# A change to a kernel

A Trainium2 kernel in raw Bass. Each change is traced through the code before it is run; then its result is given, and at the end why.

## The inputs

From the reference program:

~~~python
D_MODEL = 1024
BATCH = 1
SEQ = 256
DEPTH = 2
MEM_LEN = 256
ATTN_HEADS = 8
ATTN_WIDTH = D_MODEL // 2
ATTN_HEAD_DIM = ATTN_WIDTH // ATTN_HEADS
POOL_GROUPS = 4
POOL_WIDTH = D_MODEL // 4
POOL_GROUP_DIM = POOL_WIDTH // POOL_GROUPS
POOL_WINDOWS = (2, 4, 8, 16)
CONV_GROUPS = 4
CONV_WIDTH = D_MODEL // 4
CONV_K = 3
MIX_WIDTH = ATTN_WIDTH + POOL_WIDTH + CONV_WIDTH
IN_SPLIT_WIDTHS = (ATTN_WIDTH, ATTN_WIDTH, ATTN_WIDTH, POOL_WIDTH, CONV_WIDTH, CONV_WIDTH, CONV_WIDTH)
IN_PROJ_WIDTH = sum(IN_SPLIT_WIDTHS)
DILATED_BRANCHES = ((128, 1), (512, 4), (2048, 16))
MAX_WINDOW = 2048
Q_BLOCK = 128
NEG_INF = -1e30
REL_BUCKETS = 32
REL_MAX_DIST = 128
XATTN_HEADS = 4
XATTN_HEAD_DIM = 128
XATTN_WIDTH = XATTN_HEADS * XATTN_HEAD_DIM
D_FF_DENSE = 2816
N_EXPERTS = 8
TOP_K = 2
D_FF_EXPERT = 3584
N_DENSE = (DEPTH + 1) // 2
N_MOE = DEPTH // 2
EPS = 1e-6
kernel_name = "hybrid_dilated_pool_conv_moe_trunk"
_drawn_inputs = setup_inputs
def setup_inputs(seed: int = 0) -> dict:
    key = jax.random.key(seed)
    ks = jax.random.split(key, 24)
    f32 = jnp.float32
    def w(k, shape, fan_in):
        return jax.random.normal(k, shape, f32) * (fan_in ** -0.5)
    def gain(k, shape):
        return 1.0 + 0.02 * jax.random.normal(k, shape, f32)
    return {
        "x": jax.random.normal(ks[0], (BATCH, SEQ, D_MODEL), f32),
        "mem": jax.random.normal(ks[1], (BATCH, MEM_LEN, D_MODEL), f32),
        "rel_bias": 0.5 * jax.random.normal(ks[2], (REL_BUCKETS, ATTN_HEADS), f32),
        "mem_norm_g": gain(ks[3], (D_MODEL,)),
        "mix_norm_g": gain(ks[4], (DEPTH, D_MODEL)),
        "w_in": w(ks[5], (DEPTH, D_MODEL, IN_PROJ_WIDTH), D_MODEL),
        "conv_w": w(ks[6], (DEPTH, CONV_K, CONV_WIDTH), CONV_K),
        "pool_w": w(ks[7], (DEPTH, POOL_GROUPS, POOL_GROUP_DIM, POOL_GROUP_DIM), POOL_GROUP_DIM),
        "pool_scale": gain(ks[8], (DEPTH, POOL_WIDTH)) + 0.1 * jax.random.normal(ks[9], (DEPTH, POOL_WIDTH), f32),
        "w_out": w(ks[10], (DEPTH, MIX_WIDTH, D_MODEL), MIX_WIDTH),
        "xattn_norm_g": gain(ks[11], (DEPTH, D_MODEL)),
        "wq_x": w(ks[12], (DEPTH, D_MODEL, XATTN_WIDTH), D_MODEL),
        "wkv_x": w(ks[13], (DEPTH, D_MODEL, 2 * XATTN_WIDTH), D_MODEL),
        "wo_x": w(ks[14], (DEPTH, XATTN_WIDTH, D_MODEL), XATTN_WIDTH),
        "ffn_norm_g": gain(ks[15], (DEPTH, D_MODEL)),
        "w13_dense": w(ks[16], (N_DENSE, D_MODEL, 2 * D_FF_DENSE), D_MODEL),
        "w2_dense": w(ks[17], (N_DENSE, D_FF_DENSE, D_MODEL), D_FF_DENSE),
        "router_w": w(ks[18], (N_MOE, D_MODEL, N_EXPERTS), D_MODEL),
        "w13_moe": w(ks[19], (N_MOE, N_EXPERTS, D_MODEL, 2 * D_FF_EXPERT), D_MODEL),
        "w2_moe": w(ks[20], (N_MOE, N_EXPERTS, D_FF_EXPERT, D_MODEL), D_FF_EXPERT),
        "final_norm_g": gain(ks[21], (D_MODEL,)),
    }
def setup_inputs(seed=0):
    import zlib
    import numpy as np
    out = dict(_drawn_inputs(seed))
    spreads = {}
    factors = {'mem_norm_g': 4.799, 'xattn_norm_g': 8.0, 'final_norm_g': 7.555, 'ffn_norm_g': 3.043}
    for name, (base, spread) in spreads.items():
        noise = np.random.default_rng([zlib.crc32(name.encode()), seed]).standard_normal(out[name].shape)
        drawn = base * np.exp(spread * noise) if base else spread * noise
        out[name] = __import__('jax').numpy.asarray(drawn.astype(out[name].dtype))
    for name, factor in factors.items():
        out[name] = (out[name] * factor).astype(out[name].dtype)
    return out
~~~

## The kernel

This version passes the check below. Parts that the changes do not touch are left out, as marked.

~~~python
from contextlib import ExitStack
import numpy as np
import concourse.bass as bass
from concourse import mybir
F32, F32R, I32, BF16 = mybir.dt.float32, mybir.dt.float32r, mybir.dt.int32, mybir.dt.bfloat16
ACT = mybir.ActivationFunctionType
ALU = mybir.AluOpType
AX = mybir.AxisListType
P = 128
D = 1024
KD = D // P
T = 256
NT = T // P
DEPTH = 2
# ... lines 15 to 25 left out
FE = 3584
NE = 8
OVER = 3
ITEMS = NE + OVER
FT = 512
UNIT = 2048
RAW = 6
SPLIT = 3
LAYER_UNITS = 24
DENSE_UNITS = 36
ITEM_UNITS = 6 * (FE // FT)
DENSE_STEPS = FD // FT
ITEM_STEPS = FE // FT
MOE_BASE = DEPTH * LAYER_UNITS + DENSE_UNITS
# ... lines 40 to 67 left out
class Chain:
    def __init__(self, eng, sem):
        self.eng, self.sem, self.base, self.n = eng, sem, 0, 0
# ... lines 71 to 74 left out
    def wait(self):
        self.eng.wait_ge(self.sem, self.base + self.n)
    def link(self, ins):
        self.step(ins)
        self.wait()
    def restart(self, base):
# ... lines 81 to 89 stand in the diff
    with ExitStack() as ctx:
        _build(nc, io, ctx)
def _build(nc, io, ctx):
    def sb(name, shape, dt=F32):
        return ctx.enter_context(nc.sbuf_tensor(name, shape, dt))
    sems = {}
    def sem(name):
        if name not in sems:
# ... lines 98 to 105 stand in the diff
    xT_lo = sb("xT_lo", [P, KD, T], F32R)
    memT_hi = sb("memT_hi", [P, KD, T], F32R)
    memT_lo = sb("memT_lo", [P, KD, T], F32R)
    yT_hi = sb("yT_hi", [P, KD, T], F32R)
    yT_lo = sb("yT_lo", [P, KD, T], F32R)
    g_row = sb("g_row", [P, D])
    bias = sb("bias", [P, HEADS, T])
    qk = sb("qk", [P, 2, PAIRS, T])
# ... lines 114 to 150 left out
    first = sb("first", [P, OVER + 1])
# ... lines 152 to 154 left out
    S = prob[:, 0, 0:NT * P].rearrange("p (t r) -> p t r", t=NT)
    Sg = prob[:, 1, 0:NT * P].rearrange("p (t r) -> p t r", t=NT)
    SgT = probT[:, 0, 0:NT * P].rearrange("p (t r) -> p t r", t=NT)
    bank = [ctx.enter_context(nc.psum_tensor(f"bank{i}", [P, 512], F32)) for i in range(8)]
    skew = nc.dram_tensor("skew", [HEADS, P, SKEW_W], F32, kind="Internal")
    ident = mats[:, 0, :]
    before = mats[:, 1, :]
# ... lines 162 to 171 left out
    y_sb = qk_flat[:, 1024:2048]
    xgT_hi = yT_hi[:, 4:8, :].rearrange("p k t -> p (k t)").rearrange("p (k r) -> p k r", k=KD)
    xgT_lo = yT_lo[:, 4:8, :].rearrange("p k t -> p (k t)").rearrange("p (k r) -> p k r", k=KD)
    bias_flat = bias[:, :, :].rearrange("p h c -> p (h c)")
    def skew_stage(h):
        if h < 5:
            return bias_flat[:, h * SKEW_W:(h + 1) * SKEW_W]
# ... lines 179 to 187 stand in the diff
    @block.sync
    def _(sp):
        def load(st, u, src, width=UNIT):
            hold(sp, "raw_free", st.upto(u))
            dst = raw[:, u % RAW, 0:width]
            n = src.shape[-1]
            sp.dma_start(dst.rearrange("p (k c) -> p k c", c=n), src).then_inc(sem(f"raw{u % RAW}"), 16)
        def rows(w, k0, kn, c0, cn):
            return w.rearrange("(k p) c -> p k c", p=P)[:, k0:k0 + kn, c0:c0 + cn] if isinstance(c0, int) \
# ... lines 197 to 200 left out
        def down_units(st, u, w, j, half=False):
# ... lines 202 to 249 left out
        n_items = sp.value_load(info[0:1, 0:1], min_val=NE, max_val=ITEMS)
# ... lines 251 to 296 left out
        load_gain(3 * DEPTH + 1, gain(io["final_norm_g"]))
    @block.scalar
# ... lines 299 to 307 stand in the diff
            act.wait_ge(sem("square_act"), m + 1)
            act.wait_ge(sem("square_dve"), m + 1)
            act.activation(lnv[:, :], ss[:, :], ACT.Ln, scale=1.0 / D, bias=eps_col[:, 0:1])\
# ... lines 311 to 313 left out
            for i in range(4 if banks else 0):
                t, half = i // 2, i % 2
                act.wait_ge(sem("xT_mm"), m * 4 + i + 1)
                act.activation(dst[:, 4 * half:4 * half + 4, t * P:(t + 1) * P], banks4(banks[i]), ACT.Copy)\
                    .then_inc(sem("xT_hi"), 1)
        def silu_tiles(width, tiles, g_bank):
            for t in range(tiles):
                act.activation(hid[:, t, 0:width], bank[g_bank + t][:, 0:width], ACT.Silu)\
                    .then_inc(sem("silu"), 1)
        def hidT_hi(width, tiles, g_bank):
            for t in range(tiles):
                n = width // P
                act.activation(yT_hi[:, 0:n, t * P:(t + 1) * P], banks4(g_bank + t)[:, 0:n, :], ACT.Copy)\
                    .then_inc(sem("hidT_hi"), 1)
        act.wait_ge(sem("consts"), 1)
# ... lines 329 to 340 stand in the diff
                hi(st, u)
            used(act, st, 1)
            for b in range(2):
                act.activation(qk[:, 0, 2 * b:2 * b + 2, :], bank[4 + b][:, :].rearrange("p (c t) -> p c t", c=2),
                               ACT.Copy, scale=DH ** -0.5).then_inc(sem("q_sb"), 1)
            for u in range(4, 8):
                hi(st, u)
            used(act, st, 5)
            for t in range(NT):
                act.activation(v[:, t, :], bank[t][:, :], ACT.Copy).then_inc(sem("v_sb"), 1)
# ... lines 351 to 359 left out
            for b in range(2):
                act.activation(yT_hi[:, 4 + b, :], bank[2][:, b * T:(b + 1) * T], ACT.Copy, scale=pool_s[:, b:b + 1])\
                    .then_inc(sem("yT_hi"), 1)
            act.wait_ge(sem("conv_y"), l1)
            act.activation(yT_hi[:, 6:8, :], conv_y, ACT.Copy).then_inc(sem("yT_hi"), 1)
            for h in range(HEADS):
                act.wait_ge(sem("logits"), l * HEADS + h + 1)
                for t, (a, b) in enumerate(((0, P), (P, 3 * P))):
                    act.activation(prob[:, h % 2, a:b], prob[:, h % 2, a:b], ACT.Exp, bias=nmx[:, h % 2, t:t + 1],
                                   accum_out=den[:, t, h:h + 1]).then_inc(sem("exp"), 1)
            for t in range(NT):
                act.wait_ge(sem("yTok_mm"), l * 2 + t + 1)
# ... lines 372 to 377 stand in the diff
            used(act, st, 15)
            for b in range(2):
                act.activation(qk[:, 1, 2 * b:2 * b + 2, :], bank[4 + b][:, :].rearrange("p (c t) -> p c t", c=2),
                               ACT.Copy).then_inc(sem("xk_sb"), 1)
            hi(st, 18)
            hi(st, 19)
            used(act, st, 17)
            for t in range(NT):
                act.activation(v[:, t, :], bank[6 + t][:, :], ACT.Copy).then_inc(sem("xv_sb"), 1)
            used(act, st, 19)
            for b in range(2):
                act.activation(qk[:, 0, 2 * b:2 * b + 2, :], bank[4 + b][:, :].rearrange("p (c t) -> p c t", c=2),
                               ACT.Copy).then_inc(sem("xq_sb"), 1)
            for h in range(XHEADS):
# ... lines 392 to 394 left out
                for t in range(NT):
                    act.activation(prob[:, h % 2, t * T:(t + 1) * T], bank[6 + h % 2][:, t * T:(t + 1) * T], ACT.Exp,
                                   scale=XSCALE, bias=nmx[:, h % 2, t:t + 1],
                                   accum_out=den[:, t, h:h + 1]).then_inc(sem("xexp"), 1)
            for t in range(NT):
                act.wait_ge(sem("xyT_mm"), l * 2 + t + 1)
# ... lines 401 to 410 stand in the diff
                silu_tiles(FT, NT, 2)
                with act.Fori(1, DENSE_STEPS) as j:
                    sj = Stream(LAYER_UNITS + (j - 1) * 6, LAYER_UNITS // RAW + (j - 1))
                    hi(sj, 4)
                    hi(sj, 5)
# ... lines 416 to 432 left out
                hi(st, e + 6, 1024)
                act.wait_ge(sem("hidT_mm"), DENSE_STEPS + 1)
                hidT_hi(FT // 2, NT, 2)
                hi(st, e + 7, 1024)
            act.nop()
        act.wait_ge(sem("router_in"), 32)
        act.activation(router_hi[:, :, :], router[:, :, :], ACT.Copy).then_inc(sem("router_hi"), 1)
        act.wait_ge(sem("top_diff"), 1)
# ... lines 441 to 458 stand in the diff
                    sj = Stream(i * ITEM_UNITS + (j - 1) * 6 + MOE_BASE,
                                i * (ITEM_UNITS // RAW) + (j - 1) + MOE_BASE // RAW)
                    hi(sj, 4)
                    hi(sj, 5)
                    act.wait_ge(sem("hidT_mm"), i * ITEM_STEPS + j + MO)
                    hidT_hi(FT, 1, 2)
                    for u in range(6, 10):
                        hi(sj, u)
                    used(act, sj, 7)
                    silu_tiles(FT, 1, 2)
                e = 4 + 6 * (ITEM_STEPS - 1)
                hi(st, e)
                hi(st, e + 1)
# ... lines 472 to 490 stand in the diff
            dve.tensor_tensor_reduce(xn[:, 0, :], src[:, 0, :], src[:, 0, :], 1.0, 0.0, ALU.mult, ALU.add,
                                     ss[:, 0:1]).then_inc(sem("square_dve"), 1)
            dve.wait_ge(sem("square_dve"), m + 1)
            dve.wait_ge(sem("rstd_guess"), m + 1)
            c.step(dve.tensor_scalar(nw[:, 0, :], ss[:, :], 1.0 / D, EPS, ALU.mult, ALU.add))
            c.link(dve.tensor_tensor(nw[:, 1, :], r0[:, :], r0[:, :], ALU.mult))
            c.link(dve.tensor_tensor(nw[:, 2, :], nw[:, 0, :], nw[:, 1, :], ALU.mult))
            c.link(dve.tensor_scalar(nw[:, 1, :], nw[:, 2, :], -0.5, 1.5, ALU.mult, ALU.add))
# ... lines 499 to 503 left out
            for i in range(4 if banks else 0):
                t, half = i // 2, i % 2
# ... lines 506 to 515 stand in the diff
        def gate_tiles(width, tiles, silus):
            for t in range(tiles):
                dve.wait_ge(sem("silu"), silus + (t + 1))
                dve.tensor_tensor(hid[:, t, 0:width], hid[:, t, 0:width], bank[t][:, 0:width], ALU.mult)\
                    .then_inc(sem("hid_ready"), 1)
        def hidT_lo(width, tiles, g_bank, his):
            n = width // P
            for t in range(tiles):
# ... lines 524 to 530 stand in the diff
        c.step(dve.memset(pool_a[:, :, :], 0.0))
        c.step(dve.memset(pool_b[:, :, :], 0.0))
# ... lines 533 to 537 left out
        norm(0, mem_sb, (0, 1, 2, 3), memT_hi, memT_lo)
        dve.wait_ge(sem("x_in"), 16)
        dve.sem_inc(sem("x_ready"), 1)
        head = c.n
        with dve.Fori(0, DEPTH) as l:
# ... lines 543 to 569 left out
            dve.tensor_tensor(pooled, pooled, u_pool, ALU.subtract).then_inc(sem("pooled"), 1)
# ... lines 571 to 585 left out
            for b in range(2):
                dve.wait_ge(sem("yT_hi"), l * 5 + 2)
                dve.scalar_tensor_tensor(yT_lo[:, 4 + b, :], bank[2][:, b * T:(b + 1) * T], pool_s[:, b:b + 1],
                                         yT_hi[:, 4 + b, :].bitcast(F32), ALU.mult, ALU.subtract)\
                    .then_inc(sem("yT_lo"), 1)
            dve.wait_ge(sem("yT_hi"), l * 5 + 3)
            dve.wait_ge(sem("conv_y"), l1)
            rest(yT_lo[:, 6:8, :], conv_y, yT_hi[:, 6:8, :]).then_inc(sem("yT_lo"), 1)
# ... lines 594 to 621 left out
            for t in range(NT):
                dve.wait_ge(sem("yT_hi"), l * 5 + 4 + t)
                s = (slice(None), slice(0, 4), slice(t * P, (t + 1) * P))
# ... lines 625 to 631 stand in the diff
                lo(st, u)
            for i in range(XHEADS + 1):
# ... lines 634 to 656 left out
            for t in range(NT):
                dve.wait_ge(sem("xyT_hi"), l * 2 + t + 1)
                s = (slice(None), slice(0, 4), slice(t * P, (t + 1) * P))
# ... lines 660 to 666 stand in the diff
                st = Stream(LAYER_UNITS, LAYER_UNITS // RAW)
                for u in range(4):
                    lo(st, u)
                gate_tiles(FT, NT, 0)
                with dve.Fori(1, DENSE_STEPS) as j:
                    sj = Stream(LAYER_UNITS + (j - 1) * 6, LAYER_UNITS // RAW + (j - 1))
                    lo(sj, 4)
                    lo(sj, 5)
# ... lines 675 to 679 left out
                lo(st, e, 1024)
                lo(st, e + 1, 1024)
                hidT_lo(FT, NT, 2, (DENSE_STEPS - 1) * NT)
                lo(st, e + 2, 1024)
                lo(st, e + 3, 1024)
                lo(st, e + 4)
                lo(st, e + 5)
                gate_tiles(FT // 2, NT, DENSE_STEPS * NT)
# ... lines 688 to 694 stand in the diff
        dve.wait_ge(sem("router_in"), 32)
        dve.wait_ge(sem("router_hi"), 1)
# ... lines 697 to 710 left out
        dve.tensor_tensor(top[:, 1, :], top[:, 4, :], top[:, 0, :], ALU.subtract).then_inc(sem("top_diff"), 1)
        dve.tensor_tensor(mask[:, :, :], sel1[:, :, :], sel2[:, :, :], ALU.add).then_inc(sem("mask"), 1)
# ... lines 713 to 742 left out
        dve.tensor_copy(info[0:1, :], first[0:1, :]).then_inc(sem("info_ready"), 1)
        dve.wait_ge(sem("info_ready"), 1)
        n_items = dve.value_load(info[0:1, 0:1], min_val=NE, max_val=ITEMS)
        def select(out, places_of, with_gate):
            for t in range(NT):
                if with_gate:
                    last = dve.tensor_scalar(out[:, t, :], iota, places_of[:, 0, t:t + 1], places_of[:, 1, t:t + 1],
                                             ALU.is_equal, ALU.mult)
                else:
                    last = dve.tensor_scalar(out[:, t, :], iota, places_of[:, 0, t:t + 1], None, ALU.is_equal)
            return last
        def gathered_lo(i):
            for b in range(2):
# ... lines 756 to 761 stand in the diff
        routed = head + DEPTH * DVE_LAYER + c.n
        MO = DENSE_STEPS + 1
        MT = NT * MO
        ITEM_CHAIN = 1
        with dve.Fori(0, ITEMS) as i:
# ... lines 767 to 774 stand in the diff
                dve.wait_ge(sem("gather_mm"), i * 2 + 2)
                select(S, now[:, 1, :, :], False).then_inc(sem("select"), 1)
                with dve.Fori(1, ITEM_STEPS) as j:
                    sj = Stream(i * ITEM_UNITS + (j - 1) * 6 + MOE_BASE,
                                i * (ITEM_UNITS // RAW) + (j - 1) + MOE_BASE // RAW)
                    lo(sj, 4)
                    lo(sj, 5)
                    hidT_lo(FT, 1, 2, i * ITEM_STEPS + (j - 1) + MT)
                    for u in range(6, 10):
                        lo(sj, u)
                    gate_tiles(FT, 1, i * ITEM_STEPS + j + MT)
                e = 4 + 6 * (ITEM_STEPS - 1)
                lo(st, e)
                lo(st, e + 1)
                hidT_lo(FT, 1, 2, i * ITEM_STEPS + (ITEM_STEPS - 1) + MT)
                dve.wait_ge(sem("select_mm"), i + 1)
# ... lines 791 to 806 stand in the diff
    @block.tensor
    def _(pe):
        def passes(out, hi_l, lo_l, hi_r, lo_r, start, stop):
# ... lines 810 to 839 stand in the diff
                for half in range(2):
                    for k in range(4):
# ... lines 842 to 848 stand in the diff
        for h in range(HEADS):
            pe.matmul(bank[h][:, 0:SKEW_W], rel[:, h:h + 1].broadcast_to([BUCKETS + 1, P]), table[:, :],
# ... lines 851 to 853 left out
        with pe.Fori(0, DEPTH) as l:
            l1 = l + 1
            st = Stream(l * (LAYER_UNITS + DENSE_UNITS), l * ((LAYER_UNITS + DENSE_UNITS) // RAW))
            xs = (xT_hi, xT_lo)
            pe.wait_ge(sem("xT_lo"), l * 12 + 4)
            norm(l * 3 + 1, (0, 1, 2, 3))
            pe.wait_ge(sem("xT_lo"), l * 12 + 8)
            features_out(st, 0, 0, xs, (4, 5), True, False)
# ... lines 862 to 869 stand in the diff
            features_out(st, 8, 0, xs, (4, 5), True, False)
            features_out(st, 9, 4, xs, (4, 5), False, True)
            hold(pe, "params_in", l * 48 + 64)
            hold(pe, "pooled", l1)
            for b in range(2):
                for g in range(2):
                    r = slice(g * 64, g * 64 + 64)
                    mm = pe.matmul(bank[2][r, b * T:(b + 1) * T], pool_w[r, b, :], pooled[r, b, :],
                                   start=True, stop=True)
            mm.then_inc(sem("pool_mm"), 1)
# ... lines 880 to 882 left out
            for i in range(HEADS + 2):
# ... lines 884 to 892 left out
                if 1 <= i <= HEADS:
# ... lines 894 to 897 left out
                    for b in range(3):
                        mm = pe.transpose(bank[h % 2][:, b * P:(b + 1) * P], prob[:, h % 2, b * P:(b + 1) * P], ident)
                    mm.then_inc(sem("probT_mm"), 1)
# ... lines 901 to 909 left out
            for t in range(NT):
                pe.wait_ge(sem("y_tok"), l * 2 + t + 1)
                for k in range(4):
# ... lines 913 to 929 stand in the diff
            features_out(st, 19, 4, xs, (4, 5), False, True)
            pe.wait_ge(sem("xv_sb"), l1 * 2)
            pe.wait_ge(sem("xq_sb"), l1 * 2)
            for i in range(XHEADS + 2):
                if i < XHEADS:
# ... lines 935 to 937 left out
                    for t in range(NT):
                        mm = pe.matmul(bank[6 + h % 2][:, t * T:(t + 1) * T], qk[:, 0, h, t * P:(t + 1) * P],
                                       qk[:, 1, h, :], start=True, stop=True)
                    mm.then_inc(sem("xlogits_mm"), 1)
                if 1 <= i <= XHEADS:
# ... lines 943 to 946 left out
                    for b in range(4):
                        mm = pe.transpose(bank[h % 2][:, b * P:(b + 1) * P], prob[:, h % 2, b * P:(b + 1) * P], ident)
                    mm.then_inc(sem("xprobT_mm"), 1)
                if i >= 2:
# ... lines 951 to 953 left out
                    for t in range(NT):
                        for b in range(2):
                            a = (2 * t + b) * P
                            mm = pe.matmul(bank[2 + t][:, d], probT[:, h % 2, a:a + P], v[:, b, d],
                                           start=(b == 0), stop=(b == 1))
                    mm.then_inc(sem("xpv_mm"), 1)
            for t in range(NT):
                pe.wait_ge(sem("xy_tok"), l * 2 + t + 1)
                for k in range(4):
                    mm = pe.transpose(bank[4 + t][:, k * P:(k + 1) * P], y_tok[:, t, k * P:(k + 1) * P], ident)
# ... lines 964 to 970 stand in the diff
            def up(st, u, ks, width, xs, banks):
# ... lines 972 to 996 stand in the diff
            with pe.If(l < 1):
                st = Stream(LAYER_UNITS, LAYER_UNITS // RAW)
                clear((4, 5, 6, 7))
                up(st, 0, None, FT, xs, (0, 1))
                up(st, 2, None, FT, xs, (2, 3))
                with pe.Fori(1, DENSE_STEPS) as j:
                    sj = Stream(LAYER_UNITS + (j - 1) * 6, LAYER_UNITS // RAW + (j - 1))
# ... lines 1004 to 1006 left out
                    up(sj, 6, None, FT, xs, (2, 3))
                    down(sj, 8, NT)
                e = 4 + 6 * (DENSE_STEPS - 1)
                pe.wait_ge(sem("hid_ready"), DENSE_STEPS * NT)
                up(st, e, lambda: turn(FT, NT), FT // 2, xs, (0, 1))
                pe.wait_ge(sem("hidT_lo"), DENSE_STEPS * NT)
                up(st, e + 2, None, FT // 2, xs, (2, 3))
                down(st, e + 4, NT)
# ... lines 1015 to 1021 stand in the diff
            out, r = bank[0][:, t * NE:(t + 1) * NE], slice(t * P, (t + 1) * P)
            for k in range(KD):
                passes(out, xT_hi[:, k, r], xT_lo[:, k, r], router_hi[:, k, :], router_lo[:, k, :],
                       k == 0, False)
                mm = pe.matmul(out, xT_lo[:, k, r], router_lo[:, k, :], start=False, stop=(k == KD - 1),
                               skip_group_check=True)
        mm.then_inc(sem("router_mm"), 1)
# ... lines 1029 to 1035 left out
        n_items = pe.value_load(info[0:1, 0:1], min_val=NE, max_val=ITEMS)
        def gather(i):
            pe.wait_ge(sem("select"), i + 1)
            for b in range(2):
                for k in range(4):
                    a = (4 * b + k) * P
                    for t in range(NT):
# ... lines 1043 to 1048 stand in the diff
        gs = (xgT_hi, xgT_lo)
        with pe.Fori(0, ITEMS) as i:
# ... lines 1051 to 1058 stand in the diff
                                i * (ITEM_UNITS // RAW) + (j - 1) + MOE_BASE // RAW)
                    pe.wait_ge(sem("hid_ready"), i * ITEM_STEPS + j + MT)
                    up(sj, 4, lambda: turn(FT, 1), FT, gs, (0,))
                    pe.wait_ge(sem("hidT_lo"), i * ITEM_STEPS + j + MT)
                    up(sj, 6, None, FT, gs, (2,))
                    down(sj, 8, 1)
# ... lines 1065 to 1067 left out
                for t in range(NT):
                    mm = pe.transpose(bank[1][:, t * P:(t + 1) * P], Sg[:, t, :], ident)
                mm.then_inc(sem("select_mm"), 1)
# ... lines 1071 to 1085 stand in the diff
def kernel(**inputs):
    import concourse.bacc as bacc
# ... lines 1088 to 1099 left out
~~~

## The check

Each version is built for the chip and then run in the instruction-level simulator with its race detector on. The run must end, and the outputs must be finite and agree with the reference within bounds. A version can fail by a data race, a semaphore race, a deadlock, NaN or inf, wrong values, a read of memory that it has not written, or a refusal by the build. The simulator fills memory that was never written with NaN and refuses most reads of bytes that still belong to an earlier tile.

## Change 1, to the kernel above

~~~diff
--- before.py
+++ after.py
@@ -81,9 +81,9 @@
         self.base, self.n = base, 0
 class Stream:
     def __init__(self, first, rounds):
-        self.first, self.rounds = first, rounds
-    def upto(self, u):
-        return self.first + (u + 1)
+        self.halves, self.rounds = first * 2, rounds
+    def upto(self, u, half=1):
+        return self.halves + (2 * u + half + 1)
     def landed(self, u):
         return (self.rounds + (u // RAW + 1)) * 16
 def build(nc, io):
@@ -98,8 +98,8 @@
             sems[name] = ctx.enter_context(nc.semaphore(name))
         return sems[name]
     raw = sb("raw", [P, RAW, UNIT])
-    w_hi = sb("w_hi", [P, SPLIT, UNIT], F32R)
-    w_lo = sb("w_lo", [P, SPLIT, UNIT], F32R)
+    w_hi = sb("w_hi", [P, SPLIT, 2, UNIT // 2], F32R)
+    w_lo = sb("w_lo", [P, SPLIT, 2, UNIT // 2], F32R)
     x = sb("x", [P, NT, D])
     xn = sb("xn", [P, NT, D])
     xT_hi = sb("xT_hi", [P, KD, T], F32R)
@@ -179,9 +179,10 @@
         return (prob[:, h - 5, 0:SKEW_W] if h < 7 else probT[:, 0, 0:SKEW_W])
     def banks4(b):
         return bank[b][:, :].rearrange("p (k t) -> p k t", t=P)
+    SCATTER = (3, 1, 6, 7)
     block = ctx.enter_context(nc.Block())
     def used(eng, st, u):
-        eng.wait_ge(sem("unit_used"), st.upto(u) + SPLIT)
+        eng.wait_ge(sem("unit_used"), st.upto(u) + 2 * SPLIT)
     def hold(eng, name, count):
         eng.wait_ge(sem(name), count)
         eng.sem_inc(sem("held"), 1)
@@ -299,9 +300,11 @@
     def _(act):
         def hi(st, u, width=UNIT):
             act.wait_ge(sem(f"raw{u % RAW}"), st.landed(u))
-            act.wait_ge(sem("unit_used"), st.upto(u))
-            act.activation(w_hi[:, u % SPLIT, 0:width], raw[:, u % RAW, 0:width], ACT.Copy)\
-                .then_inc(sem("unit_hi"), 1)
+            n = width // 2
+            for half in range(2):
+                act.wait_ge(sem("unit_used"), st.upto(u, half))
+                act.activation(w_hi[:, u % SPLIT, half, 0:n], raw[:, u % RAW, half * n:(half + 1) * n], ACT.Copy)\
+                    .then_inc(sem("unit_hi"), 1)
         def norm(m, src, banks, dst):
             act.activation(xn[:, 1, :], src[:, 1, :], ACT.Square, accum_out=ss[:, 1:2])\
                 .then_inc(sem("square_act"), 1)
@@ -329,12 +332,14 @@
         for h in range(0, HEADS, 2):
             act.wait_ge(sem("skew_mm"), h + 1)
             act.activation(skew_stage(h), bank[h][:, 0:SKEW_W], ACT.Copy).then_inc(sem("skew_rows"), 1)
+        act.preload_act_table_set("natural_log_exp_and_others")
         act.wait_ge(sem("mem_in"), 16)
         norm(0, mem_sb, (0, 1, 2, 3), memT_hi)
         act.wait_ge(sem("x_in"), 16)
         with act.Fori(0, DEPTH) as l:
             l1 = l + 1
             st = Stream(l * (LAYER_UNITS + DENSE_UNITS), l * ((LAYER_UNITS + DENSE_UNITS) // RAW))
+            act.preload_act_table_set("natural_log_exp_and_others")
             act.wait_ge(sem("x_ready"), l * 3 + 1)
             norm(l * 3 + 1, x, (0, 1, 2, 3), xT_hi)
             for u in range(4):
@@ -372,6 +377,7 @@
                 act.activation(yT_hi[:, 0:4, t * P:(t + 1) * P], banks4(6 + t), ACT.Copy).then_inc(sem("yT_hi"), 1)
             for u in range(13, 17):
                 hi(st, u)
+            act.preload_act_table_set("natural_log_exp_and_others")
             act.wait_ge(sem("x_ready"), l * 3 + 2)
             norm(l * 3 + 2, x, (0, 1, 2, 3), xT_hi)
             hi(st, 17)
@@ -401,10 +407,12 @@
                 act.activation(yT_hi[:, 0:4, t * P:(t + 1) * P], banks4(4 + t), ACT.Copy).then_inc(sem("xyT_hi"), 1)
             for u in range(20, 24):
                 hi(st, u, 1024)
+            act.preload_act_table_set("natural_log_exp_and_others")
             act.wait_ge(sem("x_ready"), l * 3 + 3)
             norm(l * 3 + 3, x, (4, 5, 6, 7), xT_hi)
             with act.If(l < 1):
                 st = Stream(LAYER_UNITS, LAYER_UNITS // RAW)
+                act.preload_act_table(ACT.Silu)
                 for u in range(4):
                     hi(st, u)
                 used(act, st, 3)
@@ -441,18 +449,28 @@
         act.activation(top[:, 2, :], top[:, 1, :], ACT.Exp).then_inc(sem("top_exp"), 1)
         act.wait_ge(sem("info_ready"), 1)
         n_items = act.value_load(info[0:1, 0:1], min_val=NE, max_val=ITEMS)
+        act.preload_act_table(ACT.Silu)
         def gathered_hi(i):
             for b in range(2):
                 act.wait_ge(sem("gather_mm"), i * 2 + b + 1)
                 act.activation(xgT_hi[:, 4 * b:4 * b + 4, :], banks4(6 + b), ACT.Copy).then_inc(sem("gather_hi"), 1)
+        def rows_out(i):
+            act.wait_ge(sem("unit_used"), i * (2 * ITEM_UNITS) + 2 * (MOE_BASE + SPLIT))
+            for col in range(2):
+                act.activation(y_sb[:, col * 512:(col + 1) * 512], bank[4 + col][:, :], ACT.Copy)\
+                    .then_inc(sem("rows_sb"), 1)
         gathered_hi(0)
         MO = DENSE_STEPS + 1
         MT = NT * MO
         with act.Fori(0, ITEMS) as i:
             with act.If(n_items > i):
                 st = Stream(i * ITEM_UNITS + MOE_BASE, i * (ITEM_UNITS // RAW) + MOE_BASE // RAW)
-                for u in range(4):
-                    hi(st, u)
+                hi(st, 0)
+                hi(st, 1)
+                with act.If(i > 0):
+                    rows_out(i)
+                hi(st, 2)
+                hi(st, 3)
                 used(act, st, 3)
                 silu_tiles(FT, 1, 2)
                 with act.Fori(1, ITEM_STEPS) as j:
@@ -472,19 +490,21 @@
                 act.wait_ge(sem("hidT_mm"), i * ITEM_STEPS + ITEM_STEPS + MO)
                 hidT_hi(FT, 1, 2)
                 gathered_hi(i + 1)
-                used(act, st, e + 1)
-                act.activation(y_sb[:, 512:1024], bank[5][:, :], ACT.Copy).then_inc(sem("rows_sb"), 1)
             act.nop()
+        rows_out(n_items)
+        act.preload_act_table_set("natural_log_exp_and_others")
         act.wait_ge(sem("x_final"), 1)
         norm(3 * DEPTH + 1, x, None, None)
     @block.vector
     def _(dve):
         c = Chain(dve, sem("dve_step"))
         def lo(st, u, width=UNIT):
-            dve.wait_ge(sem("unit_hi"), st.upto(u))
-            dve.tensor_tensor(w_lo[:, u % SPLIT, 0:width], raw[:, u % RAW, 0:width],
-                              w_hi[:, u % SPLIT, 0:width].bitcast(F32), ALU.subtract)\
-                .then_inc(sem("raw_free"), 1)
+            n = width // 2
+            for half in range(2):
+                dve.wait_ge(sem("unit_hi"), st.upto(u, half))
+                dve.tensor_tensor(w_lo[:, u % SPLIT, half, 0:n], raw[:, u % RAW, half * n:(half + 1) * n],
+                                  w_hi[:, u % SPLIT, half, 0:n].bitcast(F32), ALU.subtract)\
+                    .then_inc(sem("raw_free"), 1)
         def rest(out, src, hi_part):
             return dve.tensor_tensor(out, src, hi_part.bitcast(F32), ALU.subtract)
         def norm(m, src, banks, dst_hi, dst_lo):
@@ -506,10 +526,10 @@
                 dve.wait_ge(sem("xT_hi"), m * 4 + i + 1)
                 s = (slice(None), slice(4 * half, 4 * half + 4), slice(t * P, (t + 1) * P))
                 rest(dst_lo[s], banks4(banks[i]), dst_hi[s]).then_inc(sem("xT_lo"), 1)
-        def add_to_x(st, u, first_bank):
-            used(dve, st, u)
-            for t in range(NT):
-                for col in range(2):
+        def add_to_x(st, units, first_bank):
+            for col in range(2):
+                used(dve, st, units[col])
+                for t in range(NT):
                     s = slice(col * 512, (col + 1) * 512)
                     last = dve.tensor_tensor(x[:, t, s], x[:, t, s], bank[first_bank + 2 * col + t][:, :], ALU.add)
             last.then_inc(sem("x_ready"), 1)
@@ -524,7 +544,7 @@
                 dve.wait_ge(sem("hidT_hi"), his + (t + 1))
                 s = (slice(None), slice(0, n), slice(t * P, (t + 1) * P))
                 rest(yT_lo[s], banks4(g_bank + t)[:, 0:n, :], yT_hi[s]).then_inc(sem("hidT_lo"), 1)
-        dve.sem_inc(sem("raw_free"), RAW)
+        dve.sem_inc(sem("raw_free"), 2 * RAW)
         dve.memset(eps_col[:, :], EPS).then_inc(sem("consts"), 1)
         dve.memset(zeros[:, :], 0.0).then_inc(sem("zeros"), 1)
         c.step(dve.memset(conv_u[:, :, :], 0.0))
@@ -625,7 +645,7 @@
                 rest(yT_lo[s], banks4(6 + t), yT_hi[s]).then_inc(sem("yT_lo"), 1)
             for u in range(13, 17):
                 lo(st, u)
-            add_to_x(st, 13, 0)
+            add_to_x(st, (12, 13), 0)
             dve.wait_ge(sem("x_ready"), l * 3 + 2)
             norm(l * 3 + 2, x, (0, 1, 2, 3), xT_hi, xT_lo)
             for u in range(17, 20):
@@ -660,7 +680,7 @@
                 rest(yT_lo[s], banks4(4 + t), yT_hi[s]).then_inc(sem("xyT_lo"), 1)
             for u in range(20, 24):
                 lo(st, u, 1024)
-            add_to_x(st, 23, 0)
+            add_to_x(st, (21, 23), 0)
             dve.wait_ge(sem("x_ready"), l * 3 + 3)
             norm(l * 3 + 3, x, (4, 5, 6, 7), xT_hi, xT_lo)
             with dve.If(l < 1):
@@ -688,7 +708,7 @@
                 lo(st, e + 6, 1024)
                 hidT_lo(FT // 2, NT, 2, DENSE_STEPS * NT)
                 lo(st, e + 7, 1024)
-                add_to_x(st, e + 7, 4)
+                add_to_x(st, (e + 7, e + 7), 4)
             dve.nop()
         assert c.n == DVE_LAYER, c.n
         c.restart(head + DEPTH * DVE_LAYER)
@@ -756,6 +776,12 @@
                 dve.wait_ge(sem("gather_hi"), i * 2 + b + 1)
                 rest(xgT_lo[:, 4 * b:4 * b + 4, :], banks4(6 + b), xgT_hi[:, 4 * b:4 * b + 4, :])\
                     .then_inc(sem("gather_lo"), 1)
+        def add_rows(i):
+            for n in range(4):
+                t, s = n // 2, slice(n % 2 * 512, (n % 2 + 1) * 512)
+                dve.wait_ge(sem(f"scatter_mm{n}"), i)
+                dve.tensor_tensor(x[:, t, s], x[:, t, s], bank[SCATTER[n]][:, :], ALU.add)\
+                    .then_inc(sem("scatter_add"), 1)
         dve.wait_ge(sem("dve_step"), head + DEPTH * DVE_LAYER + c.n)
         select(S, places[:, 0, :, :], False).then_inc(sem("select"), 1)
         gathered_lo(0)
@@ -767,8 +793,11 @@
             with dve.If(n_items > i):
                 c.restart(i * ITEM_CHAIN + routed)
                 st = Stream(i * ITEM_UNITS + MOE_BASE, i * (ITEM_UNITS // RAW) + MOE_BASE // RAW)
-                for u in range(4):
+                for u in range(3):
                     lo(st, u)
+                with dve.If(i > 0):
+                    add_rows(i)
+                lo(st, 3)
                 gate_tiles(FT, 1, i * ITEM_STEPS + MT)
                 c.link(dve.tensor_copy(now[:, :, :, :], places[:, bass.ds(i, 2), :, :]))
                 select(Sg, now[:, 0, :, :], True).then_inc(sem("select_gated"), 1)
@@ -791,16 +820,9 @@
                 dve.tensor_copy(SgT[:, :, :], bank[1][:, 0:NT * P].rearrange("p (t r) -> p t r", t=NT))\
                     .then_inc(sem("SgT"), 1)
                 gathered_lo(i + 1)
-                used(dve, st, e + 1)
-                dve.tensor_copy(y_sb[:, 0:512], bank[4][:, :]).then_inc(sem("rows_sb_dve"), 1)
-                for n in range(4):
-                    t, col = n // 2, n % 2
-                    dve.wait_ge(sem("scatter_mm"), i * 4 + n + 1)
-                    s = slice(col * 512, (col + 1) * 512)
-                    dve.tensor_tensor(x[:, t, s], x[:, t, s], bank[(3, 1)[n % 2]][:, :], ALU.add)\
-                        .then_inc(sem("scatter_add"), 1)
-                hold(dve, "scatter_add", i * 4 + 4)
             dve.nop()
+        add_rows(n_items)
+        hold(dve, "scatter_add", n_items * 4)
         dve.sem_inc(sem("x_final"), 1)
         c.restart(n_items * ITEM_CHAIN + routed)
         norm(3 * DEPTH + 1, x, None, None, None)
@@ -810,30 +832,31 @@
             pe.matmul(out, hi_l, hi_r, start=start, stop=False, skip_group_check=True)
             pe.matmul(out, hi_l, lo_r, start=False, stop=False, skip_group_check=True)
             return pe.matmul(out, lo_l, hi_r, start=False, stop=stop, skip_group_check=True)
-        def unit(st, u):
-            pe.wait_ge(sem("raw_free"), st.upto(u) + RAW)
-            return w_hi[:, u % SPLIT, :], w_lo[:, u % SPLIT, :]
-        def tokens_out(st, u, k0, kn, width, xs, banks, first, last, done=None):
-            h, lo_ = unit(st, u)
+        def halves(st, u):
+            for half in range(2):
+                pe.wait_ge(sem("raw_free"), st.upto(u, half) + 2 * RAW)
+                yield half, w_hi[:, u % SPLIT, half, :], w_lo[:, u % SPLIT, half, :]
+        def tokens_out(st, u, kn, width, xs, banks, first, last):
             x_hi, x_lo, k_x = xs
-            for t, b in enumerate(banks):
-                for k in range(kn):
-                    s, r = slice(k * width, (k + 1) * width), slice(t * P, (t + 1) * P)
-                    mm = passes(bank[b][:, 0:width], x_hi[:, k_x + k, r], x_lo[:, k_x + k, r], h[:, s], lo_[:, s],
-                                first and k == 0, last and k == kn - 1)
-            mm.then_inc(sem("unit_used"), 1)
-            return mm
+            n = kn // 2
+            for half, h, lo_ in halves(st, u):
+                for t, b in enumerate(banks):
+                    for k in range(n):
+                        s, r = slice(k * width, (k + 1) * width), slice(t * P, (t + 1) * P)
+                        kx = k_x + half * n + k
+                        mm = passes(bank[b][:, 0:width], x_hi[:, kx, r], x_lo[:, kx, r], h[:, s], lo_[:, s],
+                                    first and half == 0 and k == 0, last and half == 1 and k == n - 1)
+                mm.then_inc(sem("unit_used"), 1)
         def features_out(st, u, k0, xs, banks, first, last):
-            h, lo_ = unit(st, u)
             x_hi, x_lo = xs
-            for cb in range(4):
-                out = bank[banks[cb // 2]][:, (cb % 2) * T:(cb % 2) * T + T]
-                for k in range(4):
-                    s = slice(k * 512 + cb * P, k * 512 + (cb + 1) * P)
-                    mm = passes(out, h[:, s], lo_[:, s], x_hi[:, k0 + k, :], x_lo[:, k0 + k, :],
-                                first and k == 0 and cb % 2 == 0, last and k == 3)
-            mm.then_inc(sem("unit_used"), 1)
-            return mm
+            for half, h, lo_ in halves(st, u):
+                for cb in range(4):
+                    out = bank[banks[cb // 2]][:, (cb % 2) * T:(cb % 2) * T + T]
+                    for k in range(2):
+                        s, kx = slice(k * 512 + cb * P, k * 512 + (cb + 1) * P), k0 + 2 * half + k
+                        mm = passes(out, h[:, s], lo_[:, s], x_hi[:, kx, :], x_lo[:, kx, :],
+                                    first and half == 0 and k == 0 and cb % 2 == 0, last and half == 1 and k == 1)
+                mm.then_inc(sem("unit_used"), 1)
         def norm(m, banks):
             for t in range(NT):
                 pe.wait_ge(sem("xn_ready"), m * NT + t + 1)
@@ -842,7 +865,7 @@
                         a = (4 * half + k) * P
                         mm = pe.transpose(bank[banks[2 * t + half]][:, k * P:(k + 1) * P], xn[:, t, a:a + P], ident)
                     mm.then_inc(sem("xT_mm"), 1)
-        pe.sem_inc(sem("unit_used"), SPLIT)
+        pe.sem_inc(sem("unit_used"), 2 * SPLIT)
         pe.wait_ge(sem("mats_in"), 16)
         pe.wait_ge(sem("zeros"), 1)
         pe.wait_ge(sem("table_in"), 32)
@@ -862,8 +885,8 @@
             features_out(st, 1, 4, xs, (4, 5), False, True)
             features_out(st, 2, 0, xs, (6, 7), True, False)
             features_out(st, 3, 4, xs, (6, 7), False, True)
-            tokens_out(st, 4, 0, 4, 512, (xT_hi, xT_lo, 0), (0, 1), True, False)
-            tokens_out(st, 5, 0, 4, 512, (xT_hi, xT_lo, 4), (0, 1), False, True)
+            tokens_out(st, 4, 4, 512, (xT_hi, xT_lo, 0), (0, 1), True, False)
+            tokens_out(st, 5, 4, 512, (xT_hi, xT_lo, 4), (0, 1), False, True)
             features_out(st, 6, 0, xs, (2, 3), True, False)
             features_out(st, 7, 4, xs, (2, 3), False, True)
             pe.wait_ge(sem("q_sb"), l1 * 2)
@@ -913,17 +936,17 @@
                     mm = pe.transpose(bank[6 + t][:, k * P:(k + 1) * P], y_tok[:, t, k * P:(k + 1) * P], ident)
                 mm.then_inc(sem("yTok_mm"), 1)
             pe.wait_ge(sem("yT_lo"), l * 5 + 3)
-            tokens_out(st, 10, 0, 4, 512, (yT_hi, yT_lo, 4), (0, 1), True, False)
-            tokens_out(st, 11, 0, 4, 512, (yT_hi, yT_lo, 4), (2, 3), True, False)
+            tokens_out(st, 10, 4, 512, (yT_hi, yT_lo, 4), (0, 1), True, False)
+            tokens_out(st, 11, 4, 512, (yT_hi, yT_lo, 4), (2, 3), True, False)
             pe.wait_ge(sem("yT_lo"), l * 5 + 5)
-            tokens_out(st, 12, 0, 4, 512, (yT_hi, yT_lo, 0), (0, 1), False, True)
-            tokens_out(st, 13, 0, 4, 512, (yT_hi, yT_lo, 0), (2, 3), False, True)
+            tokens_out(st, 12, 4, 512, (yT_hi, yT_lo, 0), (0, 1), False, True)
+            tokens_out(st, 13, 4, 512, (yT_hi, yT_lo, 0), (2, 3), False, True)
             ms = (memT_hi, memT_lo)
             features_out(st, 14, 0, ms, (4, 5), True, False)
             features_out(st, 15, 4, ms, (4, 5), False, True)
-            tokens_out(st, 16, 0, 4, 512, (memT_hi, memT_lo, 0), (6, 7), True, False)
+            tokens_out(st, 16, 4, 512, (memT_hi, memT_lo, 0), (6, 7), True, False)
             norm(l * 3 + 2, (0, 1, 2, 3))
-            tokens_out(st, 17, 0, 4, 512, (memT_hi, memT_lo, 4), (6, 7), False, True)
+            tokens_out(st, 17, 4, 512, (memT_hi, memT_lo, 4), (6, 7), False, True)
             pe.wait_ge(sem("xT_lo"), l * 12 + 12)
             pe.wait_ge(sem("xk_sb"), l1 * 2)
             features_out(st, 18, 0, xs, (4, 5), True, False)
@@ -964,7 +987,7 @@
                 mm.then_inc(sem("xyT_mm"), 1)
             pe.wait_ge(sem("xyT_lo"), l1 * 2)
             for n in range(4):
-                tokens_out(st, 20 + n, 0, 2, 512, (yT_hi, yT_lo, 2 * (n % 2)), (2 * (n // 2), 2 * (n // 2) + 1),
+                tokens_out(st, 20 + n, 2, 512, (yT_hi, yT_lo, 2 * (n % 2)), (2 * (n // 2), 2 * (n // 2) + 1),
                            n % 2 == 0, n % 2 == 1)
             norm(l * 3 + 3, (4, 5, 6, 7))
             pe.wait_ge(sem("xT_lo"), l * 12 + 16)
@@ -972,25 +995,24 @@
                 for m in range(2):
                     if m == 1 and ks is not None:
                         ks()
-                    tokens_out(st, u + m, 0, 4, width, (xs[0], xs[1], 4 * m), banks, m == 0, m == 1)
+                    tokens_out(st, u + m, 4, width, (xs[0], xs[1], 4 * m), banks, m == 0, m == 1)
             def turn(width, tiles):
                 for t in range(tiles):
                     for k in range(width // P):
                         mm = pe.transpose(bank[2 + t][:, k * P:(k + 1) * P], hid[:, t, k * P:(k + 1) * P], ident)
                 mm.then_inc(sem("hidT_mm"), 1)
-            def down(st, u, tiles, half=False, last=False):
-                n = 1 if half else 2
+            def down(st, u, tiles, short=False, last=False):
                 for m in range(2):
-                    h, lo_ = unit(st, u + m)
-                    for t in range(tiles):
-                        for k in range(n):
+                    for half, h, lo_ in halves(st, u + m):
+                        k = m if short else 2 * m + half
+                        for t in range(tiles):
                             r = slice(t * P, (t + 1) * P)
-                            for col in range(2):
-                                s = slice(k * D + col * 512, k * D + (col + 1) * 512)
+                            for col in ((half,) if short else (0, 1)):
+                                s = slice(0, 512) if short else slice(col * 512, (col + 1) * 512)
                                 b = bank[4 + (2 * col + t if tiles == 2 else col)]
-                                mm = passes(b[:, :], yT_hi[:, m * n + k, r], yT_lo[:, m * n + k, r], h[:, s], lo_[:, s],
-                                            False, last and m == 1 and k == n - 1)
-                    mm.then_inc(sem("unit_used"), 1)
+                                mm = passes(b[:, :], yT_hi[:, k, r], yT_lo[:, k, r], h[:, s], lo_[:, s],
+                                            False, last and m == 1 and (short or half == 1))
+                        mm.then_inc(sem("unit_used"), 1)
             def clear(banks):
                 for b in banks:
                     pe.matmul(bank[b][:, :], zeros[:, 0:P], zeros[:, :], start=True, stop=False, skip_group_check=True)
@@ -1015,7 +1037,7 @@
                 pe.wait_ge(sem("hid_ready"), (DENSE_STEPS + 1) * NT)
                 turn(FT // 2, NT)
                 pe.wait_ge(sem("hidT_lo"), (DENSE_STEPS + 1) * NT)
-                down(st, e + 6, NT, half=True, last=True)
+                down(st, e + 6, NT, short=True, last=True)
             pe.nop()
         pe.wait_ge(sem("router_lo"), 1)
         for t in range(NT):
@@ -1043,6 +1065,13 @@
                         mm = pe.matmul(bank[6 + b][:, k * P:(k + 1) * P], xn[:, t, a:a + P], S[:, t, :],
                                        start=(t == 0), stop=(t == NT - 1))
                 mm.then_inc(sem("gather_mm"), 1)
+        def scatter(i):
+            pe.wait_ge(sem("rows_sb"), i * 2)
+            pe.wait_ge(sem("SgT"), i)
+            for n in range(4):
+                t, col = n // 2, n % 2
+                pe.matmul(bank[SCATTER[n]][:, :], SgT[:, t, :], y_sb[:, col * 512:(col + 1) * 512],
+                          start=True, stop=True).then_inc(sem(f"scatter_mm{n}"), 1)
         gather(0)
         MO = DENSE_STEPS + 1
         MT = NT * MO
@@ -1051,8 +1080,10 @@
             with pe.If(n_items > i):
                 st = Stream(i * ITEM_UNITS + MOE_BASE, i * (ITEM_UNITS // RAW) + MOE_BASE // RAW)
                 pe.wait_ge(sem("gather_lo"), i * 2 + 2)
+                up(st, 0, None, FT, gs, (0,))
+                with pe.If(i > 0):
+                    scatter(i)
                 clear((4, 5))
-                up(st, 0, None, FT, gs, (0,))
                 up(st, 2, None, FT, gs, (2,))
                 with pe.Fori(1, ITEM_STEPS) as j:
                     sj = Stream(i * ITEM_UNITS + (j - 1) * 6 + MOE_BASE,
@@ -1071,15 +1102,9 @@
                 gather(i + 1)
                 pe.wait_ge(sem("hidT_lo"), i * ITEM_STEPS + ITEM_STEPS + MT)
                 down(st, 4 + 6 * (ITEM_STEPS - 1), 1, last=True)
-                pe.wait_ge(sem("rows_sb"), i + 1)
-                pe.wait_ge(sem("rows_sb_dve"), i + 1)
-                for n in range(4):
-                    t, col = n // 2, n % 2
-                    if n >= 2:
-                        pe.wait_ge(sem("scatter_add"), i * 4 + n - 1)
-                    pe.matmul(bank[(3, 1)[n % 2]][:, :], SgT[:, t, :], y_sb[:, col * 512:(col + 1) * 512],
-                              start=True, stop=True).then_inc(sem("scatter_mm"), 1)
             pe.nop()
+        pe.wait_ge(sem("gather_lo"), n_items * 2 + 2)
+        scatter(n_items)
 _INPUTS = ("x", "mem", "rel_bias", "mem_norm_g", "mix_norm_g", "w_in", "conv_w", "pool_w", "pool_scale", "w_out",
            "xattn_norm_g", "wq_x", "wkv_x", "wo_x", "ffn_norm_g", "w13_dense", "w2_dense", "router_w", "w13_moe",
            "w2_moe", "final_norm_g")
~~~

### Trace

1. Inventory, in diff order.
- `Stream`: counts in halves (`self.halves = first * 2`); `landed` is unchanged.
- `w_hi`, `w_lo`: shape [P, 3, 2, 1024], same bytes.
- `SCATTER = (3, 1, 6, 7)`; `used` adds 6.
- ACT `hi`: two copies per unit; table preloads added; new `rows_out`; item loop reordered.
- DVE `lo`: two subtracts per unit; `add_to_x` takes a unit per column; `raw_free` seeded with 12; new `add_rows`; the old item tail is removed.
- PE: `halves` replaces `unit`; `tokens_out`, `features_out` and `down` are rewritten; `unit_used` seeded with 6; new `scatter`; `clear` moves behind the first `up`.
- Semaphores: `scatter_mm0..3` replace `scatter_mm`; `rows_sb_dve` is gone.

2. Do the half counts protect the `w_hi` slots? Let g = 2u + half globally. `hi` waits `unit_used` >= g+1. After half g-6 is used, the value is 6+(g-6)+1 = g+1, the same slot half three units back. For g=0 the seed 6 suffices; for g=6 it needs 7, one consumed half. At MoE item 1, unit 0, g = 2*(84+42) = 252 and the wait is 253, reached when half 246 is used. The slot protection holds.

3. `raw` slots. `load` waits `st.upto(u)` = 2u+2. Slot u-6 is free at 12+2(u-6)+2 = 2u+2. PE waits `raw_free` >= (g+1)+12, exactly after `lo` of half g. `lo` follows `unit_hi`, so both readers of `raw` are finished. `landed` stays in units, with rounds 84/6 = 14 and 42/6 = 7, consistent.

4. Does the new layout agree between writer and reader? A full unit puts raw columns 0:1024 in half 0. `features_out` takes `k * 512 + cb * P` with k in 0..1 and `kx = k0 + 2 * half + k`, giving original k 0..3. `tokens_out` with kn=4, width 512 has n=2, columns 0:1024. With width 256 the unit is 1024 wide, each half 512 wide, and s reaches 512. With kn=2 (units 20..23), n=1 and s=0:512. All lie inside what was written.

5. `down`. A full unit is two rows of 1024; half is the row, `k = 2 * m + half` covers 0..3, and columns come at `col * 512`. Short (e+6, e+7, width 1024): k = m, half is the column, s = 0:512, bank 4+2*half+t. Each (k, col) pair occurs once, and the stop falls on m=1. The counts agree: two increments per unit.

6. Accumulation bits. `features_out` now visits cb 0..3 within half 0, then again in half 1. The only start is at `half == 0 and k == 0 and cb % 2 == 0`. That clears the bank; cb=1 then finds its bits clear and overwrites, and half 1 adds to both. No second start intervenes, so the partial sums survive. `tokens_out` starts each bank once.

7. `add_to_x` by column. Col 0 reads banks 0 and 1, finished by unit 12 (`(0, 1), False, True`); col 1 reads 2 and 3, finished by 13. For (21, 23), n=0,1 fill banks 0,1 and n=2,3 fill 2,3. While DVE reads 0,1, PE writes 2,3 or later 4..7, which are different banks. The dense call uses e+7 for both. PE's next `norm` waits on `xn_ready`, which follows `x_ready`.

8. Item 0. ACT: `hi` 0,1, skip, 2,3. PE: waits `gather_lo` 2, up on bank 0, skip, clear 4,5, up on bank 2. DVE: `lo` 0..2, skip, 3. `hi` 3 needs unit 0 used, which needs `lo` 0 only. No cycle appears.

9. Item 1, can the three engines block each other? PE does `up(st, 0)`, needing units 0,1 from ACT and DVE, both issued before any new wait. ACT `rows_out(1)` waits `unit_used` >= 84 + 2*87 = 258, that is 6 + 2*126, all units before item 1; PE passed that at item 0's last `down`. `rows_sb` becomes 2. PE `scatter(1)` needs `rows_sb` 2 and `SgT` 1, the latter made in item 0. DVE `lo(2)` needs `hi(2)`, which follows `rows_out`; then `add_rows(1)` waits `scatter_mm{n}` >= 1. Then `lo(3)`. ACT's `hi(3)` needs unit 0 used, already so. A middle item i=5 has the same order with `rows_sb` 10 and `SgT` 5.

10. Banks 4,5. `clear((4, 5))` comes after `scatter(i)`, whose `rows_sb` wait of 2i covers both ACT reads. The previous `down` is covered by `rows_out`'s count.

11. Banks 6,7. They are read by `gathered_hi(i)` and `gathered_lo(i)`. PE's `gather_lo` >= 2i+2 precedes scatter(i), and DVE itself waited for `gather_hi`. Next writer is `gather(i + 1)`: it waits `select` >= i+2, and DVE issues that select after `add_rows(i)`. VectorE is a strict FIFO queue by the Trainium skill's PSUM page. That page promises queue order, not data visibility for free, so does the select's completion cover the reads? Between them DVE waits `gather_mm` and links `now`, and `add_to_x` rests on the same in-order completion with only its last increment. The select finishes after the adds have read.

12. Banks 1 and 3. Bank 1 holds the Sg transposes, read into `SgT`; `scatter` waits `SgT`. The item's later transposes into bank 1 follow PE's `hid_ready` wait of i*7+1+MT, incremented by `gate_tiles` behind `add_rows`. Bank 3 is next written in scatter(i+1), behind those waits too.

13. `y_sb` and `SgT` lifetimes. `rows_out(i+1)` writes `y_sb` only when all item-i units are used, after scatter(i) on PE, whose matmuls complete in order. `SgT` is rewritten after `select_mm` i+1, which PE issues after scatter(i). `prob` and `probT` aliases have no other printed user in the item loop.

14. Removed waits. The old per-item `hold(dve, "scatter_add", ...)` ordered one item's adds to x before the next. Are x updates of items i and i+1 still separate? Many DVE instructions and cross-engine waits lie between: hid_ready, released behind the adds, leads to `hidT_mm` on PE, to ACT's `hidT_hi`, and DVE waits on that in `hidT_lo`. So a later add is behind the earlier one's completion. The four adds inside one `add_rows` touch disjoint quarters of x.

15. Tail. n_items = N: `rows_out(N)` waits all N items' units; PE waits `gather_lo` 2N+2, supplied by `gathered_lo(i + 1)` with i=N-1; scatter(N) brings each `scatter_mm{n}` to N. Adds total 4N (i=1..N-1 inside, N outside), so the hold ends. `x_final` then precedes ACT's read. `rows_sb` reaches 2N, increased by ACT alone; no semaphore here has two producers whose order matters.

16. Builder matters. `DVE_LAYER` counts `c` steps, none added. The preload names cannot be checked; the set named holds exp and ln per the activation page, and Copy is in every set. GpSimd is not brought near PSUM; matmuls write 512 fp32 at most. Left-out lines 1065-1067 are not needed for the closure in step 12.

17. Weighing. No printed line breaks. The riskiest new access is the scatter into banks 6 and 7, still shared with gather; `pe.wait_ge(sem("gather_lo"), i * 2 + 2)` closes one side and `pe.wait_ge(sem("select"), i + 1)` in `gather` the other. The residual risk is a left-out line with a count in old units, or the preload calls. The forecast is that the version passes.

Verdict before the run: it passes the check (chance of passing: 84 in 100).

### Result

The version passed the check.

## Why change 1 passed

A near version failed with a data race:

~~~text
PsumBankConflict: PSUM bank conflict (core 0): PE WRITE(bank6) and the earlier DVE READ(bank6) both use PSUM bank 6, partitions 0-31, and nothing orders them: the earlier instruction is DVE instruction #1434 and engine PE is only synchronized with DVE instructions through #1433.
Prior Instruction I-2842 : DVE TensorTensor wait:S[gather_hi]>=R[DVE_tmp_2839] out=[dt.float32r@yT_lo_set+1024:[[2048, 128], [1, 512]]] in=[dt.float32@bank6_set:[[512, 128], [1, 512]], dt.float32@yT_hi_set+1024:[[2048, 128], [1, 512]]] op=AluOpType.subtract  update:S[gather_lo]++1
[cut]
~~~

From that version to this one (the hunks that bear on the fault; 8 others are left out):

~~~diff
--- before.py
+++ after.py
@@ -1100,4 +1104,5 @@
                 down(st, 4 + 6 * (ITEM_STEPS - 1), 1, last=True)
             pe.nop()
+        pe.wait_ge(sem("gather_lo"), n_items * 2 + 2)
         scatter(n_items)
 _INPUTS = ("x", "mem", "rel_bias", "mem_norm_g", "mix_norm_g", "w_in", "conv_w", "pool_w", "pool_scale", "w_out",
~~~

The easiest place to break is the last scatter, after the item loop. `scatter` now writes banks 6 and 7 through `SCATTER = (3, 1, 6, 7)`, and `gathered_lo` reads those banks. DVE ends its last item with the `SgT` copy and then `gathered_lo(i + 1)`. `scatter(n_items)` itself waits only on `rows_sb`, raised by ACT, and on `SgT`, raised before those reads. Neither covers them.

Inside the loop, `pe.wait_ge(sem("gather_lo"), i * 2 + 2)` stands before `scatter(i)`. After the loop, `pe.wait_ge(sem("gather_lo"), n_items * 2 + 2)` does this work: `gathered_lo(0)` gives 2 and each item run gives 2 more.

The near version lacks that last line. Its message names a PE write of bank 6 and the DVE subtract that updates `gather_lo`, the b=0 read, as instruction #1434. PE was synchronized only through #1433, likely the `SgT` copy. The message does not print the PE instruction; the tail scatter is likely. The deciding rule comes from the message and the Trainium skill's PSUM page: two engines' accesses to one bank and quadrant must be ordered.

In-loop reuse is closed on the other side by `select`: `gather(i + 1)` waits for an increment that DVE issues after `add_rows(i)`.

On a chip. No chip run of this version is shown, and a pass in the simulator leaves that open.

The trace in hindsight. The forecast was right. Step 15 decided the tail: it recounts `gather_lo` 2N+2 correctly, but only as a wait that will be met, not as the line that orders bank 6. Step 11 gives the bank 6 and 7 ordering for the loop, and step 17 names only `i * 2 + 2`, the in-loop wait, which does not cover reads for item N. Step 11 leans partly on `add_to_x` using the same in-order completion, and step 16 left the preload names unchecked; the pass settles both for the build and simulator only.

To carry over. When work is moved from a loop's end to the next trip plus a copy after the loop, check that the copy has every wait the in-loop call stands behind that orders its accesses, above all for PSUM banks newly shared with another engine's reads.
